# A change to a kernel

A Trainium2 kernel in raw Bass. Each change is traced through the code before it is run; then its result is given, and at the end why.

## The inputs

From the reference program:

~~~python
D_MODEL = 1024
BATCH = 1
SEQ = 256
DEPTH = 2
SGU_CHUNK = 128
SGU_GROUPS = 4
SGU_WIDTH = 512
SGU_GROUP_W = SGU_WIDTH // SGU_GROUPS
SSM_WIDTH = 512
SSM_GROUP = 16
SSM_GROUPS = SSM_WIDTH // SSM_GROUP
SSM_STATE = 64
DT_MIN = 0.001
DT_MAX = 0.1
ATT_HEADS = 8
HEAD_DIM = 64
ATT_WIDTH = ATT_HEADS * HEAD_DIM
MOBA_BLOCK = 256
MOBA_TOPK = 3
Q_CHUNK = 128
N_BRANCH = 3
IN_COLS = 2 * SGU_WIDTH + SSM_WIDTH + 3 * ATT_WIDTH + N_BRANCH * D_MODEL
D_FF = -(-8 * D_MODEL // (3 * 256)) * 256
DN_ALPHA = (2 * DEPTH) ** 0.25
DN_BETA = (8 * DEPTH) ** -0.25
LN_EPS = 1e-5
NEG_INF = -1e30
DEPTH_2 = 1
CTX_LEN = 256
GRID_W = 64
H_M = 8
D_HM = 64
W_M = H_M * D_HM
H_R = 8
D_HR = 64
W_R = H_R * D_HR
MIX_W = W_M + W_R
W_LORA = 64
A_LORA = 64
G_LORA = 128
CONV_K = 3
CONV_CH = 2 * W_M + 3 * W_R
SECTION_WIDTHS = (W_M, W_M, W_R, W_R, W_R, W_M, W_M, 4 * H_M, W_LORA, W_LORA, A_LORA, G_LORA)
IN_COLS_2 = sum(SECTION_WIDTHS)
CHUNK = 64
N_GROUPS = 4
E_PER_GROUP = 8
def setup_inputs(seed=0):
    out = dict(first_inputs(seed))
    for name, value in second_inputs(seed + 1).items():
        if name != "x":
            out[name + "_2"] = value
    return out
def setup_inputs(seed=0):
    import zlib
    import numpy as np
    out = dict(_drawn_inputs(seed))
    spreads = {}
    factors = {'sgu_ln_g': 5.478,
     'sgu_ln_b': 7.02,
     'sgu_b': 4.491,
     'ssm_lambda_re': 64.0,
     'ssm_lambda_im': 28.896,
     'ssm_log_dt': 27.24,
     'ssm_b_re': 37.44,
     'ssm_b_im': 35.856,
     'ssm_c_re': 23.56,
     'ssm_c_im': 30.296,
     'glu_b': 25.149,
     'm_bias_i_2': 3.523,
     'm_norm_w_2': 3.095,
     'r_kk_2': 35.754,
     'r_ka_2': 3.331,
     'r_norm_w_2': 3.056,
     'r_norm_b_2': 14.485,
     'ln2_b_2': 2.823,
     'rt_g_b_2': 4.578,
     'rt_e_b_2': 12.711}
    for name, (base, spread) in spreads.items():
        noise = np.random.default_rng([zlib.crc32(name.encode()), seed]).standard_normal(out[name].shape)
        drawn = base * np.exp(spread * noise) if base else spread * noise
        out[name] = jnp.asarray(drawn.astype(out[name].dtype))
    for name, factor in factors.items():
        out[name] = (out[name] * factor).astype(out[name].dtype)
    return out
~~~

## The kernel

This version passes the check below. Parts that the changes do not touch are left out, as marked.

~~~python
import math
from contextlib import ExitStack
import numpy as np
import concourse.bass as bass
from concourse import mybir
ALU = mybir.AluOpType
ACT = mybir.ActivationFunctionType
AX_X = mybir.AxisListType.X
F32 = mybir.dt.float32
P = 128
D = 1024
DC = D // P
T = 256
TT = T // P
DEPTH = 2
BANK = 512
# ... lines 17 to 32 left out
W_IN_ORDER = [1, 2, 0, 3, 4, 5] + list(range(6, 12))
# ... lines 34 to 46 left out
    keys = [("v", 0), ("xT", 2), ("xT", 3), ("v", 1), ("vec", 0)] + [("ssm", i) for i in range(2)]
# ... lines 48 to 88 left out
class Tickets:
    def __init__(self, phases, pick, n, counted=lambda ph, key: 1):
        self.at, base = {}, [0] * n
# ... lines 92 to 104 left out
    def value(self, key, it, ago=0):
        b, first, per = self.at[key]
# ... lines 107 to 109 left out
    def __init__(self, sem, base=0, it=0, per=0):
        self.sem, self.base, self.it, self.per, self.n = sem, base, it, per, 0
    def count(self):
        self.n += 1
        return self.it * self.per + (self.base + self.n)
# ... lines 115 to 117 left out
class Kit:
# ... lines 119 to 130 left out
        sem = lambda name: ctx.enter_context(nc.semaphore(name))
# ... lines 132 to 137 left out
        self.sem = {name: sem(name) for name in events}
        self.psum = ctx.enter_context(nc.psum_tensor("psum", [P, BANKS, BANK], F32))
        self.slot = ctx.enter_context(nc.sbuf_tensor("ring", [P, SLOTS, SLOT], F32))
    def bank(self, key):
        return self.psum[:, self.banks.at[key][0], :]
    def full(self, key):
        return self.used_up(self.closes[key]) if key in self.closes else self.bank_filled[self.banks.at[key][0]]
    def full_count(self, key, it=0, ago=0):
        if key in self.closes:
            return self.ring.value(self.closes[key], it, ago)[1] + 1
        return self.fills.value(key, it, ago)[1]
    def empty(self, key):
        return self.bank_drained[self.banks.at[key][0]]
    def empty_count(self, key, it=0):
        return self.banks.value(key, it)[1]
    def drained_count(self, key, it=0, ago=0):
        return self.banks.value(key, it, ago)[1] + 1
# ... lines 155 to 160 left out
    def landed_count(self, key, it=0):
        _, first, per = self.landings.at[key]
# ... lines 163 to 167 left out
    def count(self, name, it=0, n=None):
        unit = 16 if name.startswith("dma_") else 1
        n = self.per[name] if n is None else n
        return it * (self.per[name] * unit) + n * unit
# ... lines 172 to 177 left out
def layer_sync(sp, K, A):
    with sp.Fori(0, DEPTH) as l:
# ... lines 180 to 182 left out
        rows = lambda a: a[one].rearrange("a (k p) n -> p (a k) n", p=P)
# ... lines 184 to 216 left out
        for kind, c in list(filter(None, layer_units()))[2:]:
# ... lines 218 to 224 left out
            elif kind == "w_out":
                if c == 0:
                    sp.wait_ge(K.empty(("y", 3)), K.drained_count(("y", 3), l))
                    sp.sem_inc(K.sync_steps, 1)
                    for i, vec in enumerate((A["ln1_g"], A["ln1_b"], A["ln2_g"], A["ln2_b"])):
                        sp.dma_start(K.ln_rows[:, i, :], vec[one, :].broadcast_to([P, D])).then_inc(K.sem["dma_ln"], 16)
# ... lines 231 to 234 left out
            elif kind == "w13":
# ... lines 236 to 238 left out
                for w, m in enumerate((A["ffn_w1"], A["ffn_w3"])):
                    sp.dma_start(both[:, w], rows(m)[:, :, c * FFN_COLS:(c + 1) * FFN_COLS]).then_inc(K.landed((kind, c)), 16)
# ... lines 241 to 245 left out
def layer_tensor(pe, K):
    ident = K.ident
# ... lines 248 to 251 left out
        bank = cols(P, 4)(K.bank(key))
# ... lines 253 to 261 left out
    for l in range(DEPTH):
# ... lines 263 to 280 left out
        def tokens(name, unit, tiles=range(TT)):
            first = unit == W_IN_ORDER[0] and 0 in tiles
# ... lines 283 to 306 left out
        bank = K.bank(("vec", 0))
        pe.wait_ge(K.sem["dt_row"], K.count("dt_row", l))
        pe.transpose(bank[:, 0:P], K.vrows, ident).then_inc(K.full(("vec", 0)), 1)
# ... lines 310 to 313 left out
        bank = K.bank(("wT", 0))
# ... lines 315 to 332 left out
        def state_inputs(n):
# ... lines 334 to 340 left out
            for i, w in enumerate((K.bT_re, K.bT_im)):
                for j in range(2):
                    rows = slice(32 * (j0 + j), 32 * (j0 + j) + 32)
# ... lines 344 to 455 left out
        for tt in range(TT):
# ... lines 457 to 480 left out
        for tt in range(TT):
# ... lines 482 to 493 left out
        def down(u, keys):
# ... lines 495 to 506 left out
        for u in range(W2_UNITS - 2):
            pe.wait_ge(K.landed(("w2", u)), K.landed_count(("w2", u), l))
            down(u, list(banks)).then_inc(K.used_up(("w2", u)), 1)
        if l == DEPTH - 1:
# ... lines 511 to 513 left out
            pe.transpose(K.bank(("next", 0))[:, 0:P], K.vrows2, ident).then_inc(K.full(("next", 0)), 1)
# ... lines 515 to 517 left out
            pe.transpose(bank[:, P:P + n], K.crows[0:n, 1, :], ident[0:n, 0:n]).then_inc(K.full(("next", 1)), 1)
# ... lines 519 to 521 left out
        down(W2_UNITS - 2, [(1, hf) for hf in range(2)]).then_inc(K.used_up(("w2", W2_UNITS - 2)), 1)
# ... lines 523 to 531 left out
def layer_scalar(act, K):
    def turned_half(key, it, tt, i):
        act.wait_ge(K.full(key), K.full_count(key, it))
        bank = K.bank(key).rearrange("p (k n) -> p k n", k=4)
        act.activation(K.xT[:, 4 * i:4 * i + 4, tt * P:(tt + 1) * P], bank, ACT.Copy).then_inc(K.empty(key), 1)
    for i in range(2):
        turned_half(("open", i), 0, 0, i)
    for l in range(DEPTH):
        def drain(key, dst, fn=ACT.Copy, src=lambda bank: bank, **kw):
# ... lines 541 to 570 left out
        K.link_act = Chain(K.act_done, 0, l, ACT_LINKS)
# ... lines 572 to 574 left out
        for i, dst in enumerate((K.bT_re, K.bT_im)):
            act.wait_ge(K.full(("BT", i)), K.full_count(("BT", i), l))
            act.activation(dst, K.bank(("BT", i)), ACT.Copy).then_inc(K.empty(("BT", i)), 1)
# ... lines 578 to 585 left out
        for tt in range(TT):
# ... lines 587 to 623 left out
        for tt in range(TT):
# ... lines 625 to 633 left out
        for tt in range(TT):
# ... lines 635 to 641 left out
def layer_gpsimd(pool, K):
    for l in range(DEPTH):
        link = Chain(K.pool_done, 0, l, POOL_LINKS)
# ... lines 645 to 649 left out
        def angles(n):
# ... lines 651 to 654 left out
            pool.tensor_tensor(out, K.token.unsqueeze(1).broadcast_to([P, 2, T]),
                                    K.sv[:, 3, 2 * n:2 * n + 2].unsqueeze(2).broadcast_to([P, 2, T]), ALU.mult).then_inc(link.sem, 1)
# ... lines 657 to 684 left out
        for tt in range(TT):
# ... lines 686 to 694 left out
def layer_vector(dve, K):
    for l in range(DEPTH):
        link = Chain(K.dve_done, 0, l, 0)
        link.per = K.dve_links
# ... lines 699 to 701 left out
        dve.tensor_copy(K.vrows[64:64 + ST, :].rearrange("t (g p) -> t g p", g=2),
                                 K.dtrow[64:64 + ST, :].unsqueeze(2).broadcast_to([ST, 2, 64])).then_inc(K.sem["dt_row"], 1)
# ... lines 704 to 776 left out
        for tt in range(TT):
# ... lines 778 to 814 left out
        for tt in range(TT):
# ... lines 816 to 895 left out
        def norm(name, key, row, done):
            for tt in range(TT):
# ... lines 898 to 913 left out
                for hf in range(2):
                    part = slice(hf * BANK, (hf + 1) * BANK)
                    dve.scalar_tensor_tensor(out=x[:, part], in0=x[:, part], scalar=K.x_std[:, tt:tt + 1],
                                             in1=K.ln_rows[:, row + 1, part], op0=ALU.mult, op1=ALU.add).then_inc(K.sem[done], 1)
                if l == DEPTH - 1 and name == "x2":
                    dve.wait_ge(K.sem[done], K.count(done, l, 2 * TT + 2 * tt + 2))
# ... lines 920 to 931 left out
    K.dve_base = (DEPTH - 1) * link.per + link.n
# ... lines 933 to 943 left out
EXPERTS, GROUPS_E, PER_GROUP, D_EXPERT = 32, 4, 8, 512
# ... lines 945 to 958 left out
    keys = [None] * (len(layer_groups()) % BANKS)
# ... lines 960 to 981 left out
LAT = T // CH
JOINED = range(2, LEVELS - 1)
def wkv_groups():
    keys = [("vt", i) for i in range(CHUNKS // 2)]
# ... lines 986 to 1015 left out
    keys = [(k, hp) for k in ("ym", "yv") for hp in range(HP)]
# ... lines 1017 to 1021 left out
PLACES = 64
TOP = 2
BLOCKS = (TOP * T + EXPERTS * (PLACES - 1)) // PLACES
PAIRS = -(-BLOCKS // 2)
def pair_units():
    return [(kind, j) for j in range(2) for kind in ("pair_in", "pair_down")]
# ... lines 1028 to 1044 stand in the diff
    rk_center=4, rv_center=4, rr_center=4, mk_center=4, mq_center=4, pick=1, gate_w=1, h_m_done=1,
    conv_mk=4, conv_mq=4, kap_sq=4, ss_root=4, kh=4, bonus_in=2, cum=8,
    expo=16, masked=16, weights_m=16, h_m=4, hm_sq=4, hm_nrm=4,
    hm_c=4, zeros=1, rows_clear=1, km=1, qm=1,
)
CHUNK_EVENTS = dict(wkv_tiles=1, one_ready=1, decay=CHUNKS * ZS, hats=CHUNKS * ZS, inv_start=CHUNKS * ZS, strict=(CHUNKS + LAT) * ZS,
                    pairs=LAT * ZS)
TAIL_EVENTS = dict(
    y_ready=4, y_c=4, y_sq=4, y_nrm=4, mixed_r=4, diag=2, dma_ln3=2, dma_rt=4, dma_ln5=2,
    x3_var=2, x3_std=2, x3=2, x4_var=2, x4_std=2, x4=2, rt_exp=2, rt_e2=2, route=2,
    planned=1, chosen_at=1,
    x5_var=2, x5_std=2, x5=2,
)
def mid_sync(sp, K, A):
    rows = lambda a: a[0].rearrange("(k p) n -> p k n", p=P)
# ... lines 1060 to 1081 left out
    for c, landed in enumerate(("dma_ada_0", "dma_ada_1")):
        weights = rows(A["w_ada_2"])[:, :, c * BANK:(c + 1) * BANK]
# ... lines 1084 to 1106 left out
def mid_tensor(pe, K):
    ident = K.ident
# ... lines 1109 to 1123 left out
        bank = K.bank(key)
# ... lines 1125 to 1130 left out
    def columns(bank, i, rows):
# ... lines 1132 to 1145 left out
        bank = K.bank(("hT", s, q)).rearrange("p (k n) -> p k n", k=2)
# ... lines 1147 to 1154 left out
    for tt in range(TT):
# ... lines 1156 to 1171 left out
    bank = K.bank(("lw", 0))
    product(bank, [(w[:, kc, 32:160], K.hsT[:, kc, :]) for kc in range(DC)], ("lw", 0))
    pe.wait_ge(K.empty(("la", 0)), K.empty_count(("la", 0)))
    bank = K.bank(("la", 0))
    product(bank[0:64, :], [(w[:, kc, 160:224], K.hsT[:, kc, :]) for kc in range(DC)], ("la", 0))
    pe.wait_ge(K.empty(("lg", 0)), K.empty_count(("lg", 0)))
    bank = K.bank(("lg", 0))
# ... lines 1179 to 1201 left out
        bank = K.bank(("al", c))
# ... lines 1203 to 1212 left out
        bank = K.bank(("gl", i))
# ... lines 1214 to 1231 left out
        bank = K.bank(("mv", i))
# ... lines 1233 to 1237 left out
        bank = K.bank(("bs", i))
# ... lines 1239 to 1243 left out
    def late_col(i):
# ... lines 1245 to 1247 left out
        columns(K.bank(key), 0, K.ss_root[:, i % 2, :]).then_inc(K.full(key), 1)
    pe.wait_ge(K.sem["gates_ready"], K.count("gates_ready"))
    pe.wait_ge(K.empty(("gT", 0)), K.empty_count(("gT", 0)))
    bank = K.bank(("gT", 0))
    n = Z0 + HH
    for i in range(SB):
        ins = pe.transpose(bank[:, i * n:(i + 1) * n], K.g_row[0:n, i * P:(i + 1) * P], ident[0:n, 0:n])
# ... lines 1255 to 1259 left out
    for hp in range(HP):
# ... lines 1261 to 1267 left out
        for i in range(2):
            for h in pair:
                pe.wait_ge(K.empty(("qk", h, i)), K.empty_count(("qk", h, i)))
            for j in range(2):
                s = 2 * i + j
                for h in pair:
                    rows = HEAD_ROWS[h % 2]
# ... lines 1275 to 1279 left out
        bank = K.bank(("em", hp))
# ... lines 1281 to 1314 left out
        bank = K.bank((mean, hp))
# ... lines 1316 to 1319 left out
        bank = K.bank((var, hp))
# ... lines 1321 to 1331 left out
def mid_open_scalar(act, K, l):
    for i, (dst, n) in enumerate(((K.vec2, P), (K.taps.rearrange("p t c -> p (t c)"), 9 * CONV_CHUNKS))):
        act.wait_ge(K.full(("next", i)), K.full_count(("next", i), l))
        act.activation(dst, K.bank(("next", i))[:, 0:n], ACT.Copy).then_inc(K.empty(("next", i)), 1)
# ... lines 1336 to 1341 left out
    act.activation(K.c_strip.rearrange("p k (r n) -> p k r n", n=2), K.c_col.unsqueeze(2).broadcast_to([P, DC, STRIP // 2, 2]),
                   ACT.Copy).then_inc(K.sem["silu_c"], 1)
    K.act_base = l * ACT_LINKS + K.link_act.n
    second_std(act, K, 0)
def mid_scalar(act, K):
    link = Chain(K.act_done, K.act_base)
    def drain(key, dst, fn=ACT.Copy, n=BANK, parts=slice(None), src=lambda b: b, **kw):
# ... lines 1349 to 1372 left out
        ins = act.activation(K.row_t[r, :], K.row_t[r, :], ACT.Ln, bias=1.0)
    ins.then_inc(K.sem["gate_ln"], 1)
    drain(("lw", 0), K.lwT, ACT.Tanh)
    drain(("la", 0), K.laT[0:64, :], parts=slice(0, 64))
    drain(("lg", 0), K.lgT, ACT.Sigmoid, n=T)
    def centre(name, i, base, dst, n):
        act.wait_ge(K.full((name, i)), K.full_count((name, i)))
        bank = K.bank((name, i))
        if n == 1:
            act.activation(dst[:, i, :], bank, ACT.Copy, scale=K.taps[:, 4, base + i:base + i + 1]).then_inc(K.sem[name + "_center"], 1)
# ... lines 1383 to 1468 left out
def mid_gpsimd(pool, K):
    link = Chain(K.pool_done, K.pool_base)
# ... lines 1471 to 1485 left out
        at = 0 if z == 0 else CH - 1
# ... lines 1487 to 1493 left out
    for z in range(ZS):
        pool.tensor_copy(K.pick[:, z], K.ident[:, Z0 * z:Z0 * z + HH].unsqueeze(2).broadcast_to([P, HH, P])).then_inc(link.sem, 1)
# ... lines 1496 to 1499 left out
    pool.tensor_copy(K.c_strip_2.rearrange("p k (r n) -> p k r n", n=2),
                     K.c_col.unsqueeze(2).broadcast_to([P, DC, STRIP // 2, 2])).then_inc(K.sem["silu_c"], 1)
# ... lines 1502 to 1509 left out
    K.pool_base = link.base + link.n
def modulation(dve, K, link, m, sums):
    at = VROWS["b_ada"][0] + 24 * m
# ... lines 1513 to 1517 left out
    link = Chain(K.dve_done, K.dve_base)
# ... lines 1519 to 1543 left out
    bank = K.bank(("lif", 0))
# ... lines 1545 to 1547 left out
        ins = ts_op(K.lf_row[r, :], bank[f, :], K.bias_f[f, :], None, ALU.add)
# ... lines 1549 to 1572 left out
        ins = tt_op(K.neg_m[r, :], K.neg_G[r, :], b[r, T:], ALU.subtract)
# ... lines 1574 to 1580 left out
        bank = K.bank(key)
# ... lines 1582 to 1669 left out
        bank = K.bank(("bs", i)).rearrange("p (k n) -> p k n", k=2)
# ... lines 1671 to 1708 left out
        ins = tt_op(K.mixed[:, hp, :], K.mixed[:, hp, :], K.mixed_gate[:, hp, :], ALU.mult)
# ... lines 1710 to 1714 left out
    K.dve_base = link.base + link.n
# ... lines 1716 to 1729 left out
def chunk_at(c, z):
    first = (c // LAT) * T
# ... lines 1732 to 1738 left out
def by_pair(bank, n=P):
    return bank[:, 0:HP * n].rearrange("p (u n) -> p u n", u=HP)
def by_two(bank, n=2):
    return bank[:, 0:HP * n * CH].rearrange("p (u n t) -> p u n t", u=HP, n=n)
HEAD_ROWS = [slice(h * HD, (h + 1) * HD) for h in range(2)]
# ... lines 1744 to 1746 left out
        at = chunk_at(c, z)
# ... lines 1748 to 1750 left out
        bank = by_pair(K.bank(key), n * CH)
# ... lines 1752 to 1766 left out
        bank = by_two(K.bank(key))
# ... lines 1768 to 1775 left out
        bank = by_two(K.bank(key))
# ... lines 1777 to 1784 left out
        bank = by_two(K.bank(key))
# ... lines 1786 to 1887 left out
def wkv_scalar(act, K):
# ... lines 1889 to 1894 left out
        at = chunk_at(c, z)
# ... lines 1896 to 1899 left out
    def copy(key, dst, src):
        act.wait_ge(K.full(key), K.full_count(key))
        act.activation(dst, src, ACT.Copy).then_inc(K.empty(key), 1)
# ... lines 1903 to 1939 left out
def wkv_vector(dve, K):
    tt_op, stt = dve.tensor_tensor, dve.scalar_tensor_tensor
    spread = lambda a: a.unsqueeze(1).broadcast_to([P, HP, *a.shape[1:]])
    def hats(c, z):
        t, at = K.wkv[z], chunk_at(c, z)
        dve.wait_ge(K.sem["decay"], turn_of(c, z))
        p = t.p[:, c % 2]
        before, upto = (p[:, :, 0:CH], p[:, :, 1:CH + 1]) if z == 0 else (p[:, :, 1:CH + 1], p[:, :, 0:CH])
# ... lines 1948 to 1951 left out
        tt_op(t.kb, K.k_and_a[:, :, :, at:at + CH], t.p_inv.unsqueeze(1).broadcast_to([P, 2, HP, CH]), ALU.mult).then_inc(K.sem["hats"], 1)
# ... lines 1953 to 1957 left out
        ins = tt_op(t.strict_out(c, lat), by_two(K.bank(key))[:, :, 0:n, :], spread(K.masks[:, z, 0:n, :]), ALU.mult)
# ... lines 1959 to 1972 left out
        ins = tt_op(t.pairs_out(c, lat), by_two(K.bank(key))[:, :, 0:n, :], spread(K.masks[:, z, 0:n, :]), ALU.mult)
# ... lines 1974 to 1984 left out
    def outputs(c, z):
# ... lines 1986 to 1996 left out
        if c < CHUNKS - 1:
# ... lines 1998 to 2000 left out
            tt_op(t.s, by_pair(K.bank(key), CH), last.broadcast_to([P, HP, CH]), ALU.mult).then_inc(K.empty(key), 1)
# ... lines 2002 to 2034 left out
def wkv_tiles_gpsimd(pool, K):
    link = Chain(K.pool_done, K.pool_base)
# ... lines 2037 to 2056 left out
    pool.iota(K.rank, pattern=[[-1, EXPERTS]], base=EXPERTS, channel_multiplier=0, allow_small_or_imprecise_dtypes=True).then_inc(link.sem, 1)
# ... lines 2058 to 2060 left out
    for t in K.wkv:
# ... lines 2062 to 2065 left out
        pool.tensor_copy(t.kr[:, :, 4, :], K.one.unsqueeze(1).broadcast_to([P, HP, CH])).then_inc(link.sem, 1)
# ... lines 2067 to 2069 left out
    K.pool_base = link.base + link.n
    pool.sem_inc(K.sem["wkv_tiles"], 1)
def tail_sync(sp, K, A):
    rows = lambda a: a[0].rearrange("(k p) n -> p k n", p=P)
# ... lines 2074 to 2092 left out
    sp.wait_ge(K.sem["first_expert"], K.count("first_expert"))
# ... lines 2094 to 2099 left out
def tail_tensor(pe, K):
# ... lines 2101 to 2111 left out
        bank = K.bank(("out2", tt, hf))
# ... lines 2113 to 2127 left out
        bank = K.bank(("rt", tt))
# ... lines 2129 to 2138 left out
    for tt in range(TT):
# ... lines 2140 to 2143 left out
    for tt in range(TT):
# ... lines 2145 to 2147 left out
    for tt in range(TT):
# ... lines 2149 to 2157 left out
    first = K.bank(("pos", 0))[:, EXPERTS:2 * EXPERTS]
    pe.matmul(first, K.ones[0:1, :], K.rt_hot[0:1, 0, 1, :], start=True, stop=True).then_inc(K.full(("pos", 0)), 1)
# ... lines 2160 to 2164 left out
    for tt in range(TT):
# ... lines 2166 to 2171 left out
def tail_scalar(act, K):
# ... lines 2173 to 2176 left out
    def gate_rows(i):
        name = ("g1", "g2")[i]
        for hf in range(2):
            act.wait_ge(K.full((name, hf)), K.full_count((name, hf)))
            act.activation(K.g_rows[:, i, hf * BANK:(hf + 1) * BANK], K.bank((name, hf)), ACT.Copy).then_inc(K.empty((name, hf)), 1)
# ... lines 2182 to 2185 left out
    for tt in range(TT):
# ... lines 2187 to 2201 left out
    for tt in range(TT):
        act.wait_ge(K.sem["rt_exp"], K.count("rt_exp", 0, tt + 1))
        act.activation(K.rt_t[:, tt, 0:GROUPS_E], K.rt_t[:, tt, 0:GROUPS_E], ACT.Exp, accum_out=K.rt_s[:, tt, 0:1])
        act.activation(K.rt_s[:, tt, 1:2], K.rt_s[:, tt, 1:2], ACT.Exp).then_inc(K.sem["rt_e2"], 1)
    for tt in range(TT):
        for hf in range(2):
# ... lines 2208 to 2210 left out
            act.activation(half, bank, ACT.Copy).then_inc(K.empty(("h2", tt, hf)), 1)
# ... lines 2212 to 2231 left out
    link = Chain(K.dve_done, K.dve_base)
# ... lines 2233 to 2257 left out
    for tt in range(TT):
# ... lines 2259 to 2276 left out
    for tt in range(TT):
        route(dve, K, link, tt)
    plan(dve, K, link)
    K.dve_base = link.base + link.n
def route(dve, K, link, tt):
    tt_op, ts_op, stt = dve.tensor_tensor, dve.tensor_scalar, dve.scalar_tensor_tensor
    dve.wait_ge(K.full(("rt", tt)), K.full_count(("rt", tt)))
    bank = K.bank(("rt", tt))
# ... lines 2285 to 2288 left out
    def first_best(hot, values, n):
        dve.tensor_reduce(s[:, 2:3], values, AX_X, ALU.max).then_inc(link.sem, 1)
        dve.wait_ge(link.sem, link.count())
        stt(out=hot, in0=values, scalar=s[:, 2:3], in1=K.rank[:, 0:n], op0=ALU.is_equal, op1=ALU.mult).then_inc(link.sem, 1)
# ... lines 2293 to 2295 left out
        ts_op(hot, hot, s[:, 3:4], None, ALU.is_equal).then_inc(link.sem, 1)
# ... lines 2297 to 2307 left out
    tt_op(eight(le), eight(le), t[:, G:2 * G].unsqueeze(2).broadcast_to([P, G, PER_GROUP]), ALU.add).then_inc(link.sem, 1)
# ... lines 2309 to 2311 left out
    if tt == 0:
        n = 2 * PAIRS + 1
        ts_op(K.owner[:, n:n + 1], s[:, 3:4], -1.0, float(EXPERTS), ALU.mult, ALU.add).then_inc(link.sem, 1)
        dve.wait_ge(link.sem, link.count())
        dve.tensor_copy(K.block_expert[:, n:n + 1], K.owner[:, n:n + 1]).then_inc(K.sem["first_expert"], 1)
# ... lines 2317 to 2336 left out
def plan(dve, K, link):
# ... lines 2338 to 2341 left out
    blocks, ends, first, apart = (K.plan[:, k, :] for k in range(4))
# ... lines 2343 to 2345 left out
        ins = stt(out=blocks, in0=total, scalar=float(k * PLACES), in1=blocks, op0=ALU.is_gt, op1=ALU.add)
# ... lines 2347 to 2356 left out
    tt_op(first, ends, blocks, ALU.subtract).then_inc(link.sem, 1)
    dve.wait_ge(link.sem, link.count())
    stt(out=apart, in0=first, scalar=-float(PLACES), in1=its, op0=ALU.mult, op1=ALU.mult).then_inc(link.sem, 1)
    dve.wait_ge(link.sem, link.count())
    stt(out=first, in0=first, scalar=1.0, in1=its, op0=ALU.add, op1=ALU.subtract).then_inc(link.sem, 1)
    dve.wait_ge(link.sem, link.count())
    for tt in range(TT):
# ... lines 2364 to 2366 left out
        stt(out=K.chosen[:, tt, :], in0=first, scalar=float(PLACES), in1=pos, op0=ALU.mult, op1=ALU.add).then_inc(link.sem, 1)
        stt(out=t, in0=pos, scalar=float(PLACES), in1=apart, op0=ALU.is_lt, op1=ALU.mult).then_inc(K.empty(("pos", tt)), 1)
# ... lines 2369 to 2372 left out
        for k in range(TOP):
            tt_op(t, K.chosen[:, tt, :], K.rt_hot[:, tt, 1 + k, :], ALU.mult).then_inc(link.sem, 1)
            dve.wait_ge(link.sem, link.count())
            dve.tensor_reduce(K.place[:, tt, k:k + 1], t, AX_X, ALU.add).then_inc(link.sem, 1)
            dve.wait_ge(link.sem, link.count())
def owners(dve, K, link):
# ... lines 2379 to 2387 left out
    ts_op(K.owner[:, 0:n], K.owner[:, 0:n], float(EXPERTS - 1), None, ALU.min).then_inc(link.sem, 1)
    dve.wait_ge(link.sem, link.count())
    dve.tensor_copy(K.block_expert[:, 0:n + 1], K.owner[:, 0:n + 1]).then_inc(K.sem["planned"], 1)
def pair_sync(sp, K, A):
    sp.wait_ge(K.sem["planned"], K.count("planned"))
    blocks = block_count(sp, K)
    with sp.Fori(0, PAIRS) as i, sp.If(i * 2 < blocks):
        experts = [sp.value_load(K.block_expert[0:1, bass.ds(i * 2 + j, 1)], min_val=0, max_val=EXPERTS - 1) for j in range(2)]
        for unit, sources in (("pair_in", (A["ex_gate_2"], A["ex_up_2"])), ("pair_down", (A["ex_down_2"],))):
            for j, e in enumerate(experts):
# ... lines 2398 to 2406 left out
def pair_tensor(pe, K):
    for tt in range(TT):
        for hf in range(2):
            pe.wait_ge(K.empty(("h2", tt, hf)), K.drained_count(("h2", tt, hf)))
    def gather(q, bank):
        for u in range(4):
            kc = 4 * q + u
            for tt in range(TT):
                ins = pe.matmul(bank[:, u * P:(u + 1) * P], K.x_hat[:, tt, kc * P:(kc + 1) * P], K.chosen_at[:, tt, :],
                                start=tt == 0, stop=tt == TT - 1)
        return ins
    pe.wait_ge(K.sem["one_chosen"], K.count("one_chosen"))
    pe.wait_ge(K.empty(("xg1", 0)), K.empty_count(("xg1", 0)))
    bank = K.bank(("xg1", 0))
    for kc in range(DC):
        for tt in range(TT):
            ins = pe.matmul(bank[:, kc * PLACES:(kc + 1) * PLACES], K.x_hat[:, tt, kc * P:(kc + 1) * P],
                            K.chosen_at[:, tt, 0:PLACES], start=tt == 0, stop=tt == TT - 1)
    ins.then_inc(K.full(("xg1", 0)), 1)
    pe.wait_ge(K.landed(("one_in", 0)), K.landed_count(("one_in", 0)))
    gate, up = (w.rearrange("p (k n) -> p k n", k=DC) for w in K.pair_w["pair_in", 1])
    pe.wait_ge(K.empty(("xg1", 0)), K.drained_count(("xg1", 0)))
    pe.wait_ge(K.empty(("in1", 0)), K.empty_count(("in1", 0)))
    bank = K.bank(("in1", 0))
    for kc in range(DC):
        pe.matmul(bank[0:PLACES, :], K.xg[:, kc, 0:PLACES], up[:, kc, :], start=kc == 0, stop=kc == DC - 1)
        ins = pe.matmul(bank[PLACES:P, :], K.xg[:, kc, 0:PLACES], gate[:, kc, :], start=kc == 0, stop=kc == DC - 1)
    ins.then_inc(K.full(("in1", 0)), 1)
    pe.wait_ge(K.sem["chosen_at"], K.count("chosen_at"))
# ... lines 2436 to 2446 stand in the diff
    for kc in range(EC):
        ins = pe.transpose(K.bank(("hidT1", 0))[:, kc * PLACES:(kc + 1) * PLACES], hid[:, kc, :], K.ident[0:PLACES, 0:PLACES])
    ins.then_inc(K.full(("hidT1", 0)), 1)
    pe.wait_ge(K.landed(("one_down", 0)), K.landed_count(("one_down", 0)))
    pe.wait_ge(K.empty(("hidT1", 0)), K.drained_count(("hidT1", 0)))
    pe.wait_ge(K.empty(("down1", 0)), K.empty_count(("down1", 0)))
    w = K.pair_w["pair_down", 1][0].rearrange("p (k n) -> p k n", k=EC)
    bank = K.bank(("down1", 0))
    for kc in range(EC):
        for hf in range(2):
# ... lines 2457 to 2463 stand in the diff
            key = ("put1", tt, hf)
            pe.wait_ge(K.empty(key), K.empty_count(key))
            pe.matmul(K.bank(key), K.put_T[0:PLACES, tt, :], K.p_out[0:PLACES, hf, :], start=True, stop=True).then_inc(K.full(key), 1)
    for q in range(2):
        pe.wait_ge(K.empty(("first", q)), K.drained_count(("first", q)))
    blocks = block_count(pe, K)
    with pe.Fori(0, PAIRS) as i, pe.If(i * 2 < blocks):
        def in_products(j):
            mine = slice(j * PLACES, (j + 1) * PLACES)
# ... lines 2473 to 2476 left out
            for kc in range(DC):
                pe.matmul(bank[0:PLACES, :], K.xg[:, kc, mine], up[:, kc, :], start=kc == 0, stop=kc == DC - 1)
                ins = pe.matmul(bank[PLACES:P, :], K.xg[:, kc, mine], gate[:, kc, :], start=kc == 0, stop=kc == DC - 1)
            ins.then_inc(K.full(("in", j)), 1)
        def hidden_turned(j):
            pe.wait_ge(K.sem["hid"], K.count("hid", i, j + 1))
            pe.wait_ge(K.empty(("hidT", j)), K.empty_count(("hidT", j), i))
            bank = K.bank(("hidT", j))
            pe.sem_inc(K.tensor_steps, 1)
            hid = K.p_hid[0:PLACES, j, :].rearrange("t (p k) -> t k p", k=EC)
            for kc in range(EC):
                ins = pe.transpose(bank[:, kc * PLACES:(kc + 1) * PLACES], hid[:, kc, :], K.ident[0:PLACES, 0:PLACES])
            ins.then_inc(K.full(("hidT", j)), 1)
        def out_products(j):
            pe.wait_ge(K.landed(("pair_down", j)), K.landed_count(("pair_down", j), i))
            w = K.pair_w["pair_down", j][0].rearrange("p (k n) -> p k n", k=EC)
            pe.wait_ge(K.empty(("hidT", j)), K.drained_count(("hidT", j), i))
            pe.wait_ge(K.empty(("down", j)), K.empty_count(("down", j), i))
            bank = K.bank(("down", j))
# ... lines 2496 to 2499 left out
            ins.then_inc(K.full(("down", j)), 1)
        def gathered(q):
            pe.wait_ge(K.empty(("xg", q)), K.empty_count(("xg", q), i))
            gather(q, K.bank(("xg", q))).then_inc(K.full(("xg", q)), 1)
        for q in range(2):
            pe.wait_ge(K.empty(("xg", q)), K.drained_count(("xg", q), i, ago=1))
# ... lines 2506 to 2523 stand in the diff
                pe.wait_ge(K.empty(("put", tt, hf)), K.empty_count(("put", tt, hf), i))
                pe.matmul(K.bank(("put", tt, hf)), K.put_T[:, tt, :], K.p_out[:, hf, :], start=True, stop=True).then_inc(
                    K.full(("put", tt, hf)), 1)
def pair_scalar(act, K):
    act.wait_ge(K.full(("xg1", 0)), K.full_count(("xg1", 0)))
    act.activation(K.xg[:, :, 0:PLACES], K.bank(("xg1", 0)).rearrange("p (k n) -> p k n", k=DC), ACT.Copy).then_inc(
# ... lines 2530 to 2538 stand in the diff
    for q in range(2):
        act.wait_ge(K.full(("first", q)), K.full_count(("first", q)))
        act.activation(K.xg[:, 4 * q:4 * q + 4, :], by_pair(K.bank(("first", q))), ACT.Copy).then_inc(K.empty(("first", q)), 1)
    blocks = block_count(act, K)
    with act.Fori(0, PAIRS) as i, act.If(i * 2 < blocks):
        def silu(j):
            act.wait_ge(K.empty(("in", j)), K.drained_count(("in", j), i, ago=1))
            act.wait_ge(K.full(("in", j)), K.full_count(("in", j), i))
            act.activation(K.p_silu[0:PLACES, j, :], K.bank(("in", j))[PLACES:P, :], ACT.Silu).then_inc(K.sem["silu"], 1)
        def hidden_turned(j):
            act.wait_ge(K.full(("hidT", j)), K.full_count(("hidT", j), i))
            bank = K.bank(("hidT", j))[:, 0:EC * PLACES].rearrange("p (k n) -> p k n", k=EC)
            act.activation(K.p_hidT[:, j], bank, ACT.Copy).then_inc(K.empty(("hidT", j)), 1)
# ... lines 2552 to 2559 stand in the diff
            act.activation(K.xg[:, 4 * q:4 * q + 4, :], by_pair(K.bank(("xg", q))), ACT.Copy).then_inc(K.empty(("xg", q)), 1)
def choose(dve, K, link, at, n, done):
    slots = K.token[:, at:at + n]
    for tt in range(TT):
        ins = dve.tensor_scalar(K.hit[:, tt, 0, 0:n], slots, K.place[:, tt, 0:1], None, ALU.is_equal)
    ins.then_inc(link.sem, 1)
    dve.wait_ge(link.sem, link.count())
    for tt in range(TT):
# ... lines 2568 to 2585 stand in the diff
def gated_output(dve, K, j, hf, bank):
    part = slice(hf * PLACES, (hf + 1) * PLACES)
    return dve.tensor_tensor(K.p_out[j * PLACES:(j + 1) * PLACES, hf, :], bank[part, :],
                             K.g_rows[part, 1, hf * BANK:(hf + 1) * BANK], ALU.mult)
def pair_vector(dve, K):
    link = Chain(K.place_done)
    choose(dve, K, link, 0, PLACES, "one_chosen")
    more = Chain(K.dve_done, K.dve_base)
# ... lines 2594 to 2602 stand in the diff
    dve.wait_ge(K.full(("xg1", 0)), K.full_count(("xg1", 0)))
    choose(dve, K, link, 0, 2 * PLACES, "chosen_at")
    gate_2(dve, K)
    dve.wait_ge(K.sem["one_silu"], K.count("one_silu"))
    dve.tensor_tensor(K.p_hid[0:PLACES, 0, :], K.p_silu[0:PLACES, 0, :], K.bank(("in1", 0))[0:PLACES, :], ALU.mult).then_inc(
        K.sem["one_hid"], 1)
    dve.wait_ge(K.sem["one_hid"], K.count("one_hid"))
# ... lines 2610 to 2615 stand in the diff
    dve.wait_ge(K.sem["one_out"], K.count("one_out"))
    dve.sem_inc(K.empty(("down1", 0)), 1)
    for hf in range(2):
        for tt in range(TT):
            key = ("put1", tt, hf)
            part = slice(hf * BANK, (hf + 1) * BANK)
            dve.wait_ge(K.full(key), K.full_count(key))
            dve.scalar_tensor_tensor(out=K.acc[:, tt, part], in0=K.x_tok[:, tt, part], scalar=ALPHA_2, in1=K.bank(key),
                                     op0=ALU.mult, op1=ALU.add).then_inc(K.empty(key), 1)
            dve.wait_ge(K.empty(key), K.drained_count(key))
    link.end()
    assert link.n == FIRST_LINKS, link.n
# ... lines 2628 to 2634 stand in the diff
                K.sem["hid"], 1)
            dve.wait_ge(K.sem["hid"], K.count("hid", i, j + 1))
            dve.sem_inc(K.empty(("in", j)), 1)
        def out(j):
            dve.wait_ge(K.full(("down", j)), K.full_count(("down", j), i))
            for hf, name in enumerate(("out_low", "out_high")):
                gated_output(dve, K, j, hf, K.bank(("down", j))).then_inc(K.sem[name], 1)
            for name in ("out_low", "out_high"):
                dve.wait_ge(K.sem[name], K.count(name, i, j + 1))
            dve.sem_inc(K.empty(("down", j)), 1)
        hidden(0)
# ... lines 2646 to 2652 stand in the diff
        choose(dve, K, link, 2 * PLACES, 2 * PLACES, "chosen_at")
        for hf in range(2):
            for tt in range(TT):
# ... lines 2656 to 2663 left out
    link = Chain(K.dve_done, K.dve_base)
    for tt in range(TT):
# ... lines 2666 to 2668 left out
    for tt in range(TT):
# ... lines 2670 to 2678 left out
class Arena:
    def __init__(self, sbuf, size):
        self.sbuf, self.size, self.at, self.top = sbuf, size, 0, 0
    def __call__(self, *shape):
# ... lines 2683 to 2688 left out
        if len(shape) > 1:
            view = view.rearrange(f"p ({' '.join(names)}) -> p {' '.join(names)}", **dict(zip(names, shape)))
# ... lines 2691 to 2693 left out
    K.x_tok, K.xT = tile(TT, D), tile(DC, T)
    K.early = tile.sbuf[:, tile.at:tile.at + EARLY * SLOT].rearrange("p (c k n) -> p c k n", c=EARLY, k=DC)
    K.uT, K.v_ln, K.zssm, K.y_g, K.oT, K.av = (tile(WC, T) for _ in range(6))
    K.v_ln = K.v_ln.rearrange("p a b -> p (a b)").rearrange("p (a b) -> p a b", a=TT)
    K.av = K.av.rearrange("p a b -> p (a b)").rearrange("p (a b) -> p a b", a=TT)
    at = tile.at
    K.qT, K.kT = tile(WC, T), tile(WC, T)
    tile.at = at
    K.merged = tile(DC, T)
    at = tile.at
    assert K.early.shape[1] * SLOT <= 6 * WC * T + DC * T
    K.hT = tile(FC, T)
    tile.at = at
    K.gates = tile(3 * DC, T)
    K.bT_re, K.bT_im = tile(BANK), tile(BANK)
    K.cT_re, K.cT_im = tile(WC, P), tile(WC, P)
    K.b_nat_re, K.b_nat_im = tile(ST, 32), tile(ST, 32)
    K.c_nat_re, K.c_nat_im = tile(WC, P), tile(WC, P)
    K.w_nat, K.wT = tile(WC, P), tile(WC, P)
    K.vrows, K.vec, K.dtrow, K.sgu_bias = tile(P), tile(P), tile(2), tile(W5)
# ... lines 2714 to 2768 left out
def second_tiles(K, tile):
# ... lines 2770 to 2795 left out
    rows = tile(6, BANK)
    K.li_row, K.lf_row, K.row_t, K.b_row, K.G_row, K.g_row = (rows[:, i, :] for i in range(6))
    K.guard, K.den_abs = K.li_row, K.lf_row
    K.hn_c, K.hn_sq = split(flat(rows[:, 2:4, :]), HP), split(K.G_row, 2)
# ... lines 2800 to 2817 left out
    top, tile.at = tile.at, rest
    K.wkv = [Wkv(tile) for _ in range(ZS)]
    tile.at = max(tile.at, top)
# ... lines 2821 to 2827 stand in the diff
    K.diag, K.rt_w, K.tail_t = tile(DC, P), tile(DC, GROUPS_E + EXPERTS), tile(BANK)
    K.p_hid, K.p_out = (flat(K.h2T[:, 4 * i:4 * i + 4, :]).rearrange("p (j n) -> p j n", j=2) for i in range(2))
    K.p_hidT = tile(2 * EC, PLACES).rearrange("p (j k) n -> p j k n", j=2)
    K.hit = tile(3 * TT, P).rearrange("p (t k) n -> p t k n", t=TT)
# ... lines 2832 to 2837 stand in the diff
    assert tile.at <= dead
    ring = [K.slot[:, i, :] for i in range(SLOTS)]
    K.pair_w = {("pair_in", 0): ring[0:2], ("pair_down", 0): ring[2:3], ("pair_in", 1): own[0:2], ("pair_down", 1): own[2:3]}
def constants(pool, K):
# ... lines 2842 to 2848 left out
    fill((K.ident, 0.0))
    pool.affine_select(out=K.ident, in_=K.ident, compare_op=ALU.not_equal, fill=1.0, base=0,
# ... lines 2851 to 2854 left out
    pool.iota(K.token, pattern=[[1, T]], base=0, channel_multiplier=0, allow_small_or_imprecise_dtypes=True).then_inc(link.sem, 1)
    pool.wait_ge(link.sem, link.count())
    for lo, n, base in ((0, P, 0), (P, T, -P)):
        part = K.distance[:, lo:lo + n]
# ... lines 2859 to 2864 left out
    for n in range(STRIPS):
        pool.tensor_tensor(K.sel, K.sel, K.ident[:, STRIP * n:STRIP * n + 2], ALU.add).then_inc(link.sem, 1)
# ... lines 2867 to 2954 left out
~~~

## The check

Each version is built for the chip and then run in the instruction-level simulator with its race detector on. The run must end, and the outputs must be finite and agree with the reference within bounds. A version can fail by a data race, a semaphore race, a deadlock, NaN or inf, wrong values, a read of memory that it has not written, or a refusal by the build. The simulator fills memory that was never written with NaN and refuses most reads of bytes that still belong to an earlier tile.

## Change 1, to the kernel above

~~~diff
--- before.py
+++ after.py
@@ -1028,17 +1028,17 @@
 def first_units():
     return [None, None, ("one_in", 0), ("one_down", 0)]
 def first_groups():
-    keys = [("xg1", 0), ("first", 0), ("first", 1), ("in1", 0), ("putT1", 0), ("hidT1", 0), ("down1", 0)]
+    keys = [("xg1", 0), ("first", 0), ("first", 1), ("in1", 0), ("rows", 0), ("hidT1", 0), ("down1", 0), ("rows", 1)]
     return keys + [("put1", tt, hf) for hf in range(2) for tt in range(TT)]
 def first_closes():
     return {("in1", 0): ("one_in", 0), ("down1", 0): ("one_down", 0)}
 def pair_groups():
-    keys = [("in", 0), ("in", 1), ("hidT", 0), ("putT", 0), ("down", 0), ("hidT", 1), ("xg", 0), ("down", 1), ("xg", 1)]
+    keys = [("in", 0), ("in", 1), ("hidT", 0), None, ("down", 0), ("hidT", 1), ("xg", 0), ("down", 1), ("xg", 1)]
     keys += [("put", tt, hf) for hf in range(2) for tt in range(TT)]
     return keys + [None] * (-len(keys) % BANKS)
 def pair_closes():
     return {("in", j): ("pair_in", j) for j in range(2)} | {("down", j): ("pair_down", j) for j in range(2)}
-ONE_EVENTS = dict(one_chosen=1, one_weighted=1, one_silu=1, one_hid=1, one_out=2, first_expert=1)
+ONE_EVENTS = dict(routed=1, one_chosen=1, one_weighted=1, one_silu=1, one_hid=1, one_out=2, first_expert=1)
 PAIR_EVENTS = dict(weighted=1, silu=2, hid=2, out_low=2, out_high=2)
 MID_EVENTS = dict(
     dma_vec=17, dma_ctx=1, dma_lora=3, silu_c=2, mod=1, nrm_var=3, nrm_std=3, nrm=3, dma_ada_0=1, dma_ada_1=1, gate_x=1, gate_ln=1, gates_ready=1,
@@ -2436,11 +2436,15 @@
     for q in range(2):
         pe.wait_ge(K.empty(("first", q)), K.empty_count(("first", q)))
         gather(q, K.bank(("first", q))).then_inc(K.full(("first", q)), 1)
-    pe.wait_ge(K.sem["one_weighted"], K.count("one_weighted"))
-    pe.wait_ge(K.empty(("putT1", 0)), K.empty_count(("putT1", 0)))
-    for tt in range(TT):
-        ins = pe.transpose(K.bank(("putT1", 0))[0:PLACES, tt * P:(tt + 1) * P], K.weight_at[:, tt, 0:PLACES], K.ident)
-    ins.then_inc(K.full(("putT1", 0)), 1)
+    pe.wait_ge(K.sem["routed"], K.count("routed"))
+    for n, columns in enumerate((K.first_place, K.rt_s[:, :, 4:6])):
+        pe.wait_ge(K.empty(("rows", n)), K.empty_count(("rows", n)))
+        for k in range(TOP):
+            for tt in range(TT):
+                at = k * T + tt * P
+                ins = pe.matmul(K.bank(("rows", n))[:, at:at + P], columns[:, tt, k:k + 1].broadcast_to([P, P]), K.ident,
+                                start=True, stop=True)
+        ins.then_inc(K.full(("rows", n)), 1)
     pe.wait_ge(K.sem["one_hid"], K.count("one_hid"))
     pe.wait_ge(K.empty(("hidT1", 0)), K.empty_count(("hidT1", 0)))
     hid = K.p_hid[0:PLACES, 0, :].rearrange("t (p k) -> t k p", k=EC)
@@ -2457,7 +2461,7 @@
             ins = pe.matmul(bank[hf * PLACES:(hf + 1) * PLACES, :], K.p_hidT[:, 0, kc, :],
                             w[:, kc, hf * BANK:(hf + 1) * BANK], start=kc == 0, stop=kc == EC - 1)
     ins.then_inc(K.full(("down1", 0)), 1)
-    pe.wait_ge(K.empty(("putT1", 0)), K.drained_count(("putT1", 0)))
+    pe.wait_ge(K.sem["one_weighted"], K.count("one_weighted"))
     for hf in range(2):
         pe.wait_ge(K.sem["one_out"], K.count("one_out", 0, hf + 1))
         for tt in range(TT):
@@ -2506,18 +2510,13 @@
         in_products(0)
         in_products(1)
         hidden_turned(0)
-        pe.wait_ge(K.sem["weighted"], K.count("weighted", i))
-        pe.wait_ge(K.empty(("putT", 0)), K.empty_count(("putT", 0), i))
-        for tt in range(TT):
-            ins = pe.transpose(K.bank(("putT", 0))[:, tt * P:(tt + 1) * P], K.weight_at[:, tt, :], K.ident)
-        ins.then_inc(K.full(("putT", 0)), 1)
         out_products(0)
         hidden_turned(1)
         pe.wait_ge(K.sem["chosen_at"], K.count("chosen_at", i, 2))
         gathered(0)
         out_products(1)
         gathered(1)
-        pe.wait_ge(K.empty(("putT", 0)), K.drained_count(("putT", 0), i))
+        pe.wait_ge(K.sem["weighted"], K.count("weighted", i))
         for hf, name in enumerate(("out_low", "out_high")):
             pe.wait_ge(K.sem[name], K.count(name, i))
             for tt in range(TT):
@@ -2530,9 +2529,10 @@
         K.empty(("xg1", 0)), 1)
     act.wait_ge(K.full(("in1", 0)), K.full_count(("in1", 0)))
     act.activation(K.p_silu[0:PLACES, 0, :], K.bank(("in1", 0))[PLACES:P, :], ACT.Silu).then_inc(K.sem["one_silu"], 1)
-    act.wait_ge(K.full(("putT1", 0)), K.full_count(("putT1", 0)))
-    act.activation(K.put_T[0:PLACES].rearrange("p a b -> p (a b)"), K.bank(("putT1", 0))[0:PLACES, 0:T], ACT.Copy).then_inc(
-        K.empty(("putT1", 0)), 1)
+    for n in range(2):
+        act.wait_ge(K.full(("rows", n)), K.full_count(("rows", n)))
+        act.activation(K.rows_at[:, n], K.bank(("rows", n)).rearrange("p (k t) -> p k t", k=TOP), ACT.Copy).then_inc(
+            K.empty(("rows", n)), 1)
     act.wait_ge(K.full(("hidT1", 0)), K.full_count(("hidT1", 0)))
     act.activation(K.p_hidT[:, 0], K.bank(("hidT1", 0))[:, 0:EC * PLACES].rearrange("p (k n) -> p k n", k=EC), ACT.Copy).then_inc(
         K.empty(("hidT1", 0)), 1)
@@ -2552,8 +2552,6 @@
         silu(0)
         silu(1)
         hidden_turned(0)
-        act.wait_ge(K.full(("putT", 0)), K.full_count(("putT", 0), i))
-        act.activation(K.put_T.rearrange("p a b -> p (a b)"), K.bank(("putT", 0))[:, 0:T], ACT.Copy).then_inc(K.empty(("putT", 0)), 1)
         hidden_turned(1)
         for q in range(2):
             act.wait_ge(K.full(("xg", q)), K.full_count(("xg", q), i))
@@ -2568,18 +2566,13 @@
         ins = dve.scalar_tensor_tensor(out=K.chosen_at[:, tt, 0:n], in0=slots, scalar=K.place[:, tt, 1:2], in1=K.hit[:, tt, 0, 0:n],
                                        op0=ALU.is_equal, op1=ALU.add)
     ins.then_inc(K.sem[done], 1)
-def weigh(dve, K, link, n, done):
-    slots = K.token[:, 0:n]
-    for tt in range(TT):
-        for k in range(TOP):
-            ins = dve.tensor_scalar(K.hit[:, tt, 1 + k, 0:n], slots, K.place[:, tt, k:k + 1], K.rt_s[:, tt, 4 + k:5 + k],
-                                    ALU.is_equal, ALU.mult)
-    ins.then_inc(link.sem, 1)
+def weigh(dve, K, link, rows, done):
+    hit = K.hit[rows].rearrange("p t k n -> p (t k n)")[:, 0:TOP * T].rearrange("p (k t) -> p k t", k=TOP)
+    dve.scalar_tensor_tensor(out=hit, in0=K.rows_at[rows, 0], scalar=K.place_of[rows], in1=K.rows_at[rows, 1],
+                             op0=ALU.is_equal, op1=ALU.mult).then_inc(link.sem, 1)
     dve.wait_ge(link.sem, link.count())
-    for tt in range(TT):
-        ins = dve.tensor_tensor(K.weight_at[:, tt, 0:n], K.hit[:, tt, 1, 0:n], K.hit[:, tt, 2, 0:n], ALU.add)
-    ins.then_inc(K.sem[done], 1)
-PLACE_LINKS, FIRST_LINKS = 4, 5
+    dve.tensor_tensor(K.put_T[rows].rearrange("p a b -> p (a b)"), hit[:, 0, :], hit[:, 1, :], ALU.add).then_inc(K.sem[done], 1)
+PLACE_LINKS, FIRST_LINKS = 4, 6
 def gate_2(dve, K):
     for i in range(2):
         dve.wait_ge(K.empty(("g2", i)), K.drained_count(("g2", i)))
@@ -2594,9 +2587,10 @@
     owners(dve, K, more)
     for tt in range(TT):
         route_weights(dve, K, more, tt)
+    dve.tensor_copy(K.first_place, K.place)
+    dve.tensor_scalar(K.place_of, K.distance[:, 0:1], -1.0, None, ALU.mult).then_inc(K.sem["routed"], 1)
     K.dve_base = more.base + more.n
-    weigh(dve, K, link, PLACES, "one_weighted")
-    dve.wait_ge(K.sem["one_weighted"], K.count("one_weighted"))
+    dve.wait_ge(K.sem["routed"], K.count("routed"))
     dve.wait_ge(K.sem["one_chosen"], K.count("one_chosen"))
     dve.tensor_scalar(K.place, K.place, float(PLACES), None, ALU.subtract).then_inc(link.sem, 1)
     dve.wait_ge(link.sem, link.count())
@@ -2610,6 +2604,12 @@
     dve.sem_inc(K.empty(("in1", 0)), 1)
     dve.wait_ge(K.full(("first", 1)), K.full_count(("first", 1)))
     choose(dve, K, link, 2 * PLACES, 2 * PLACES, "chosen_at")
+    for n in range(2):
+        dve.wait_ge(K.empty(("rows", n)), K.drained_count(("rows", n)))
+    weigh(dve, K, link, slice(0, PLACES), "one_weighted")
+    dve.wait_ge(K.sem["one_weighted"], K.count("one_weighted"))
+    dve.tensor_scalar(K.place_of, K.place_of, float(PLACES), None, ALU.add).then_inc(link.sem, 1)
+    dve.wait_ge(link.sem, link.count())
     dve.wait_ge(K.full(("down1", 0)), K.full_count(("down1", 0)))
     for hf in range(2):
         gated_output(dve, K, 0, hf, K.bank(("down1", 0))).then_inc(K.sem["one_out"], 1)
@@ -2628,7 +2628,7 @@
     blocks = block_count(dve, K)
     with dve.Fori(0, PAIRS) as i, dve.If(i * 2 < blocks):
         link = Chain(K.place_done, FIRST_LINKS, i, PLACE_LINKS)
-        weigh(dve, K, link, 2 * PLACES, "weighted")
+        weigh(dve, K, link, slice(0, P), "weighted")
         def hidden(j):
             dve.wait_ge(K.sem["silu"], K.count("silu", i, j + 1))
             dve.tensor_tensor(K.p_hid[0:PLACES, j, :], K.p_silu[0:PLACES, j, :], K.bank(("in", j))[0:PLACES, :], ALU.mult).then_inc(
@@ -2646,7 +2646,8 @@
         hidden(1)
         out(0)
         out(1)
-        dve.wait_ge(K.full(("putT", 0)), K.full_count(("putT", 0), i))
+        dve.wait_ge(K.sem["weighted"], K.count("weighted", i))
+        dve.tensor_scalar(K.place_of, K.place_of, 2.0 * PLACES, None, ALU.add)
         dve.tensor_scalar(K.place, K.place, 2.0 * PLACES, None, ALU.subtract).then_inc(link.sem, 1)
         dve.wait_ge(link.sem, link.count())
         dve.wait_ge(K.full(("xg", 1)), K.full_count(("xg", 1), i))
@@ -2821,7 +2822,7 @@
     K.sel, K.eps, K.g_col_2, K.late_raw = tile(2), tile(2), tile(2, DC), tile(len(LATE), 2 * (BANK // P))
     K.c_strip, K.c_strip_2 = (a[:, 0:DC * STRIP].rearrange("p (k r) -> p k r", r=STRIP) for a in (K.row_t, flat(K.bonus_in)))
     tile.at = rest
-    K.chosen_at, K.weight_at, K.put_T, K.xg = tile(TT, P), tile(TT, P), tile(TT, P), tile(DC, P)
+    K.chosen_at, K.put_T, K.xg = tile(TT, P), tile(TT, P), tile(DC, P)
     K.p_silu = tile(2, D_EXPERT)
     assert tile.at <= tail
     tile.at = tail
@@ -2832,6 +2833,7 @@
     K.ended, K.owner = tile(2 * PAIRS, EXPERTS), tile(2 * PAIRS + 2)
     K.chosen, K.plan, K.place = tile(TT, EXPERTS), tile(4, EXPERTS), tile(TT, TOP)
     own = [tile(SLOT) for _ in range(2)]
+    K.rows_at, K.first_place, K.place_of = tile(2, TOP * T).rearrange("p n (k t) -> p n k t", k=TOP), tile(TT, TOP), tile(1)
     tile.at = gone
     own += [tile(SLOT)]
     K.acc = tile(TT, D)
~~~

### Trace

1. The hunks, in order.
- Bank lists: `first_groups` loses `("putT1", 0)` and gains `("rows", 0)` at index 4 and `("rows", 1)` at index 7, so 11 keys become 12. `pair_groups` has `None` where `("putT", 0)` stood. `ONE_EVENTS` gains `routed=1`.
- PE, first block: the wait on `one_weighted` and two transposes become a wait on `routed` and eight matmuls into two banks. Before `put1` it waits on `one_weighted`.
- PE, loop: the `putT` transposes go, and the puts wait on `weighted`.
- ACT: two copies into `K.rows_at`; both `put_T` copies go.
- DVE: `weigh` is rewritten over `K.hit`, `K.rows_at`, `K.place_of` and `K.put_T`. `FIRST_LINKS` goes from 5 to 6. `first_place` and `place_of` are produced, and `weigh` moves after the second `choose`.
- DVE, loop: `weigh` takes `slice(0, P)`, and a wait on `weighted` plus a `place_of` step are added.
- Tiles: `weight_at` goes; `rows_at` (1024 floats), `first_place` (4) and `place_of` (1) come.

2. Banks, with positions relative to `xg1` = 0: `first` 1 and 2, `in1` 3, `rows0` 4, `hidT1` 5, `down1` 6, `rows1` 7, `put1` at 8 to 11, which are banks 0, 1, 2 and 3. PE runs rows0, rows1, hidT1, down1, which differs from key order, but the four banks are distinct, so no per-bank sequence is reversed. The previous holder of bank 7 comes from the earlier phase, and PE waits `K.empty(("rows", n))` before filling. Each put waits its own `empty_count`; the previous holders `xg1`, `first` and `in1` are drained by ACT or by `dve.sem_inc(K.empty(("in1", 0)), 1)`. The class `Tickets` is left out in its body, but trailing `None` keys already exist in the loop phase.

3. Loop banks start at 0 again: in0 0, in1 1, hidT0 2, None 3, down0 4, hidT1 5, xg0 6, down1 7, xg1 0, puts 1, 2, 3, 4, then three `None`. The list is still 9 + 4 + 3 = 16, two rounds of 8. On trip 0 in0 follows `("put1", 0, 0)`, drained by DVE before its loop; on trip 1 it follows xg1 of trip 0, which PE covers with `drained_count(("xg", q), i, ago=1)`. The loop's down1 in bank 7 follows `rows1` on trip 0 and its own previous down1 later. No two live groups share a bank.

4. The row product. `columns[:, tt, k:k+1].broadcast_to([P, P])` is the stationary operand, [128, 128] with step 0, and `K.ident` is moving. The Trainium skill's TensorE page gives `lhsT.T @ rhs`, so out[m, n] = sum over p of c[p]·ident[p, n] = c[n] on every partition. Offsets 0, 128, 256 and 384 fill 512 fp32, one bank exactly. Does the second `start=True` damage the first? The Trainium skill's PSUM page says it clears bits, not data, and each piece is a single closed matmul, so nothing is lost. Integer places and fp32 weights meet one 1.0 and zeros, so equality tests remain sound. The skill does not forbid a step of 0 in the stationary operand.

5. The new `weigh`. `rows_at[:, 0]` is [k, t] places and `rows_at[:, 1]` is [k, t] weights; `at = k * T + tt * P` matches `(k t)`. The output `hit` is 512 of 768 floats. The scalar `K.place_of[rows]` is [64, 1] or [128, 1]. The sum of both halves gives `put_T[slot, token]`, 256 wide, the layout the former transpose produced. All operands are in SBUF and start at partition 0.

6. Values of `place_of`. It starts as `-distance[:, 0]`; the iota that fills `distance` is left out, and only base 0 for the first part is visible, consistent with token minus partition, hence p. The first `weigh` compares p with the unshifted `first_place` for slots 0 to 63. Then +64: trip 0 compares p + 64, trip 1 p + 192, trip i p + 64 + 128i. The old form subtracted 64 and then 128 per trip from `place`. They agree.

7. Producers of the PE operands. `first_place` is copied without an increment, then `place_of` posts `routed`. The Trainium skill's TensorE page calls DVE strict FIFO, and the kernel uses one increment on the last of several DVE writes in `choose`. `rt_s` columns 4 and 5 were read on DVE by the old `weigh` at this same place, so they were ready. The subtraction on `K.place` follows a wait on `routed`, so the copy has finished reading.

8. Does `put_T` have its orders? First use: `one_weighted` is awaited by PE before `put1`, which reads rows 0 to 63, just what was written. Loop: DVE rewrites `put_T` on trip 0 after waiting `K.full` of all four `put1`, hence after PE read it. For later trips the final put section is partly left out at 2656, but it runs over the same `hf` and `tt` to accumulate the puts. PE waits `weighted` = i + 1, and DVE cannot post the next one until PE has put.

9. Link counts on `place_done`: choose 1, subtract 2, choose 3, choose 4, weigh 5, `place_of` add 6. This equals `FIRST_LINKS` = 6. In the loop the `place_of` step posts nothing, and its link count is unchanged at `PLACE_LINKS`. Is that bare step safe for the next trip's `weigh`? The next DVE instruction increments `link.sem`, and DVE waits for it; in-order completion covers the bare step.

10. Waiting cycle? PE: gathers, rows (needs `routed`), hidT1 (needs `one_hid`), down1. ACT: silu, rows copies, hidT1 copy. DVE: `routed` early, `one_hid`, second choose, rows drained, `weigh`, down1. Every wait points backward. The removed wait on `full(("putT", 0))` has no remaining increment to match.

11. `K.hit` is now overlaid. Old `weigh` wrote `hit[:, tt, 1 + k]`, disjoint from `choose`'s `hit[:, tt, 0]`. The new one writes floats 0 to 511, which contain `hit[:, 0, 0]` (0–127) and `hit[:, 1, 0]` (384–511). In the first block the second `choose` ends with `ins.then_inc(K.sem[done], 1)` and DVE does not wait for it; the rows waits do not depend on it. So `weigh` writes on rows 0–63 what the preceding DVE instruction reads. This is write-after-read on one engine, not read-after-write. The Trainium skill's VectorE page says a following op does not start until the pipe empties, while denying a same-engine read-after-write. A later write therefore meets bytes already consumed. `plan` does wait between the read of `first` and its rewrite, so a stricter detector is conceivable; this stays the main doubt. In the opposite direction, the wait on `weighted` precedes `choose` in the loop.

12. Space. `weight_at` frees 256 floats below `tail`, which only relaxes that assertion. The 1029 new floats (4116 bytes) follow two own slots; the region's bound is left out, so no total can be formed. `put_T`, `xg` and `p_silu` slide down by 256 floats inside the same area and are each written before being read: `put_T` by `weigh`, `xg` by the `xg1` copy, `p_silu` by ACT.

13. Weighing. Counts, banks, layouts and the shift of `place_of` all close. The riskiest access is `weigh`'s write of `K.hit` right after `choose` reads it; strict DVE order with the drained pipe closes it, unless the detector wants a semaphore for it. Unseen space is the second risk. A pass is forecast, with a data race as the likeliest alternative.

Verdict before the run: it passes the check (chance of passing: 69 in 100).

### Result

The version failed with a data race.

~~~text
RaceCondition: Single-core race (core 0)
WRITE(arena) without proper synchronization with prior op READ(arena) which is DVE instruction #1234, but this WRITE is only synchronized with DVE instructions through #1233.
Prior Instruction I-12892 : DVE TensorScalarPtr wait:S[place_done]>=4 out=[dt.float32@arena_set+22691:[[40856, 128], [1, 128]]] in=[dt.float32@arena_set+256:[[40856, 128], [1, 128]], dt.float32@arena_set+30894:[[40856, 128], [1, 1]], dt.float32@arena_set+28611:[[40856, 128], [1, 128]]] op0=AluOpType.is_equal reverse0=False op1=AluOpType.add reverse1=False apply_transpose=False is_tensor_scalar_addr=False is_scalar_tensor_tensor=True is_tensor_tensor_scan=False negate_second_output=False 
Current Instruction I-12896 : DVE TensorScalarPtr wait:S[bank7_drained]>=82 out=[dt.float32@arena_set+28611:[[40856, 64], [1, 512]]] in=[dt.float32@arena_set+39089:[[40856, 64], [1, 512]], dt.float32@arena_set+40117:[[40856, 64], [1, 1]], dt.float32@arena_set+39601:[[40856, 64], [1, 512]]] op0=AluOpType.is_equal reverse0=False op1=AluOpType.mult reverse1=False apply_transpose=False is_tensor_scalar_addr=False is_scalar_tensor_tensor=True is_tensor_tensor_scan=False negate_second_output=False  update:S[place_done]++1
~~~

## Trying a fix

Step 11 found this. I-12892 is the second `choose` reading `hit[:, 0, 0]` at arena 28611 (#1234). I-12896 is `weigh` writing 512 floats there, ordered only through #1233. DVE must await `chosen_at` at 2; the loop's next-trip `weigh` has no printed guard either.

~~~diff
--- before.py
+++ after.py
@@ -2607,4 +2607,5 @@
     for n in range(2):
         dve.wait_ge(K.empty(("rows", n)), K.drained_count(("rows", n)))
+    dve.wait_ge(K.sem["chosen_at"], K.count("chosen_at", 0, 2))
     weigh(dve, K, link, slice(0, PLACES), "one_weighted")
     dve.wait_ge(K.sem["one_weighted"], K.count("one_weighted"))
@@ -2629,4 +2630,5 @@
     with dve.Fori(0, PAIRS) as i, dve.If(i * 2 < blocks):
         link = Chain(K.place_done, FIRST_LINKS, i, PLACE_LINKS)
+        dve.wait_ge(K.sem["chosen_at"], K.count("chosen_at", i, 2))
         weigh(dve, K, link, slice(0, P), "weighted")
         def hidden(j):
~~~

The second `choose` raises `chosen_at` to 2 on its last instruction, so the wait covers both reads of `K.hit`. At trip i the semaphore stands at i + 2, which DVE itself has already posted, so no deadlock arises. No link count or tile changes. What remains is a fault that the race hid: the sign in `distance`, the slid tiles, or a left-out wait around the puts. Chance of passing: 86 in 100.

The patched version passed the check.

The run confirms that the two waits satisfy the check; no chip run was made. The first wait cures the fault: `weigh` cannot start until both reads have finished. The loop wait, which rests on left-out lines 2656 to 2663, was not tested alone and may be redundant. The try's "second `choose`" is the third call in `pair_vector`, after `"one_chosen"` and `choose(dve, K, link, 0, 2 * PLACES, "chosen_at")`.

## Why change 1 failed

The rule comes from the message: to this check, a write after a read on the same engine, like this one, also needs a semaphore wait or an explicit drain that covers the reader. Before the change, `weigh` wrote in `K.hit` only `hit[:, tt, 1 + k]`, bytes that `choose` never reads, so no wait was needed there.

Whether a chip would be harmed is unclear. The Trainium skill's VectorE page reports a stale read after a write on one engine, and says that a next op that is not held starts earlier. The run shows only what the check demands for a write after a read.

The trace in hindsight. Step 11 went wrong. It found the exact overlap and the missing wait, then closed the doubt with "A later write therefore meets bytes already consumed". That assumed that the check accepts DVE order for a write after a read, and step 13 repeats it with "strict DVE order with the drained pipe closes it". The same VectorE section says that the DRAIN is not a data-visibility fence and lets an unheld op start earlier.

The printed code pointed the other way. `plan` waits between reading `first` into `apart` and rewriting `first`. The last `choose` before the loop rewrites `K.hit` only after `dve.wait_ge(K.full(("first", 1)), ...)`, which PE posts after waiting on `chosen_at`.

Step 11 also checked only `weigh` before `choose` within the loop. From one trip's `choose` to the next trip's `weigh` the overlap returns. Whether that was a second race cannot be told: lines 2656 to 2663 are left out, and a wait there on a later DVE increment, like the one after each `put1` accumulation, would cover the readers. The patched version orders that pair by its own wait in either case.

To carry over. When scratch that was split into disjoint parts is flattened or reused, list the last DVE reader of each overlapped part, across the loop's back edge too, and demand a semaphore wait or an explicit drain that covers that reader before the new DVE write. FIFO order alone does not satisfy this check for such a DVE pair.
